# A change to a kernel

A Trainium2 kernel in raw Bass. Each change is traced through the code before it is run; then its result is given, and at the end why.

## The inputs

From the reference program:

~~~python
D_MODEL = 1024
BATCH = 1
SEQ = 512
DEPTH = 2
CHUNK = 64
N_MIXERS = 2
RWKV_HEAD = 64
RWKV_HEADS = D_MODEL // RWKV_HEAD
DECAY_LORA = 64
AAA_LORA = 64
MV_LORA = 32
GATE_LORA = 160
GN_EPS = 64e-5
CONV_WIDTH = 31
FFN_CONV_WIDTH = 3
D_FF = 2816
MEM_TOKENS = 256
XATTN_HEADS = 4
XATTN_HEAD_DIM = D_MODEL // XATTN_HEADS
NORM_EPS = 1e-6
LN_EPS = 1e-5
DEPTH_2 = 1
Q_BLOCK = 128
GLA_HEADS = 4
GLA_DK = 64
GLA_DV = 128
GLA_LOWRANK = 16
GLA_TAU = 16.0
FOX_HEADS = 8
FOX_HD = 64
CONV_W = 3
EPS = 1e-6
GLA_WIDTH = GLA_HEADS * GLA_DV
FOX_WIDTH = FOX_HEADS * FOX_HD
IN_SPLITS = (GLA_HEADS * GLA_DK, GLA_HEADS * GLA_DK, GLA_WIDTH, GLA_WIDTH, GLA_LOWRANK,
             FOX_WIDTH, FOX_WIDTH, FOX_WIDTH, FOX_HEADS, D_MODEL, D_MODEL)
IN_COLS = sum(IN_SPLITS)
IN_OFFSETS = tuple(int(v) for v in np.cumsum(IN_SPLITS)[:-1])
_drawn_inputs = setup_inputs
def setup_inputs(seed=0):
    out = dict(first_inputs(seed))
    for name, value in second_inputs(seed + 1).items():
        if name != "x":
            out[name + "_2"] = value
    return out
def setup_inputs(seed=0):
    import zlib
    import numpy as np
    out = dict(_drawn_inputs(seed))
    spreads = {}
    factors = {'mem_norm_g': 4.211,
     'norm_xattn_g': 6.365,
     'rwkv_w1': 2.908,
     'rwkv_w2': 2.832,
     'rwkv_ln_b': 3.326,
     'conv_b_in': 4.234,
     'conv_ln_b': 4.352,
     'conv_b_out': 2.736,
     'norm_mix_g_2': 3.566,
     'gla_alpha_b_2': 3.462,
     'gla_out_norm_g_2': 8.0,
     'fox_q_norm_g_2': 8.0,
     'fox_k_norm_g_2': 8.0,
     'gate_b_2': 3.801,
     'norm_ffn_g_2': 12.033,
     'conv_b_2': 16.646,
     'norm_final_g_2': 7.821}
    for name, (base, spread) in spreads.items():
        noise = np.random.default_rng([zlib.crc32(name.encode()), seed]).standard_normal(out[name].shape)
        drawn = base * np.exp(spread * noise) if base else spread * noise
        out[name] = __import__('jax').numpy.asarray(drawn.astype(out[name].dtype))
    for name, factor in factors.items():
        out[name] = (out[name] * factor).astype(out[name].dtype)
    return out
~~~

## The kernel

This version passes the check below. Parts that the changes do not touch are left out, as marked.

~~~python
from contextlib import ExitStack
import numpy as np
import concourse.bass as bass
from concourse import mybir
F32 = mybir.dt.float32
F32R = mybir.dt.float32r
ALU = mybir.AluOpType
ACT = mybir.ActivationFunctionType
AX = mybir.AxisListType
P = 128
D = 1024
KT = D // P
T = 512
# ... lines 14 to 16 left out
BLOCKS = 8
SLOTS = 4
CH = 64
NCH = T // CH
# ... lines 21 to 57 left out
def constants():
# ... lines 59 to 62 left out
    common = np.concatenate([f(s == t), np.ones((P, P), np.float32), f(same64)], 1)
# ... lines 64 to 69 left out
    scan = np.broadcast_to(f(np.arange(T) % CH != 0)[None, :], (P, T))
# ... lines 71 to 83 left out
    return {
        "c_common": common,
# ... lines 86 to 106 left out
class Plan:
    def __init__(self):
        self.total, self.first = {}, {}
    def take(self, stage, **counts):
        for what, n in counts.items():
            self.first[stage, what] = self.total.get(what, 0)
            self.total[what] = self.first[stage, what] + n
# ... lines 114 to 116 left out
    def __call__(self, stage, what):
        return self.first[stage, what]
def build_program(nc, dram):
# ... lines 120 to 173 left out
    with ctx:
        cursor = [2048]
        def size(shape):
            return 4 * int(np.prod(shape[1:]))
        def at(name, shape, dtype, offset):
            assert offset + size(shape) <= nc.sbuf_usable_end, (name, offset)
            return nc.alloc_sbuf_tensor_at(name, shape, dtype, offset=offset)
        def place(name, shape, dtype=F32):
            t = at(name, shape, dtype, cursor[0])
            cursor[0] += (size(shape) + 31) // 32 * 32
# ... lines 184 to 195 left out
        common = place("common", [P, 3 * P])
# ... lines 197 to 205 left out
        ident, ones, blk64 = (common[:, j * P:(j + 1) * P] for j in range(3))
# ... lines 207 to 214 left out
        seq = {n: place("seq_" + n, [P, 16, 4, CH]) for n in "wakr"}
        v_at = cursor[0]
        seq["v"] = place("seq_v", [P, 16, 4, CH])
# ... lines 218 to 233 left out
        def core(name, shape):
            r = next(r for r in room if r[0] + size(shape) <= r[1])
            r[0] += size(shape)
            return at("core_" + name, shape, F32, r[0] - size(shape))
        def both(name, shape):
            return [core(name + str(j), shape) for j in range(2)]
        TMA = core("tma", [P, 4, 384])
        TZ = core("tz", [P, 4, 256])
        TBK = both("tbk", [P, 4, 256])
        AR = both("ar", [P, 4, 192])
        BE = both("be", [P, 4, 192])
        c_core = core("consts", [P, CONST_COLS["c_core"]])
        BB, KB, VB = (core(n, [P, 4, P]) for n in ("bb", "kb", "vb"))
        XX, UU, SS = (core(n, [P, 4, P]) for n in ("x", "u", "s"))
        VT, AD, ND, T1, AO32, AO64 = (both(n, [P, 4, P]) for n in ("vt", "ad", "nd", "t1", "ao32", "ao64"))
        CC = both("c", [P, 4, CH])
# ... lines 250 to 318 left out
        psum = ctx.enter_context(nc.psum_tensor("psum", [P, 8, T], F32))
        bank = [psum[:, i, :] for i in range(8)]
# ... lines 321 to 373 left out
        PPE = numbered("AC", "N", "BE", "T")
        PV, PA = {"load": 1, "AC": 2, "N": 4, "BE": 6}, {"load": 1, "V": 2, "T": 4}
# ... lines 376 to 384 left out
        def _(sp):
            for j in range(4):
                sp.dma_start(xt[:, 2 * j:2 * j + 2, 1:T + 1], dram["x"][:, 2 * j:2 * j + 2, :]).then_inc(x_in[j], 16)
                if j == 1:
                    sp.dma_start(par[:, :], dram["par"]).then_inc(par_in, 16)
            sp.dma_start(common[:, :], dram["c_common"]).then_inc(common_in, 16)
            sp.dma_start(selk[:, :, :], dram["c_prep"].rearrange("p (k h) -> p k h", k=4)).then_inc(selk_in, 16)
            with sp.Fori(0, UNITS // SLOTS) as i:
                for s in range(SLOTS):
                    sp.wait_ge(split_done, i * SLOTS + s + 1)
                    sp.dma_start(raw[:, s, :], dram["weights"][i * SLOTS + s]).then_inc(raw_in[s], 16)
        @block.gpsimd
        def _(pool):
            pool.sem_inc(split_done, UC)
            with pool.Fori(0, UNITS // SLOTS) as i:
                for s in range(SLOTS):
                    pool.wait_ge(split_hi, i * SLOTS + s + 1)
                    pool.tensor_tensor(wl[:, s, :], raw[:, s, :], wh[:, s, :].bitcast(F32),
                                       ALU.subtract).then_inc(split_done, 1)
        @block.tensor
        def _(pe):
            pe.sem_inc(units_used, UC)
            pe.sem_inc(sq_used, SC)
            pe.sem_inc(core_pe, NCPE)
            pe.sem_inc(bonus_mm, SC)
            def product(out, slot, b, hi, lo, start, stop):
                w_h, w_l = wh[:, slot, b * P:(b + 1) * P], wl[:, slot, b * P:(b + 1) * P]
                pe.matmul(out, w_h, hi, start=start, stop=False)
                pe.matmul(out, w_h, lo, start=False, stop=False)
                return pe.matmul(out, w_l, hi, start=False, stop=stop)
            def split_unit(u):
                pe.wait_ge(split_done, u + 1 + UC)
            def free_bank(t):
                pe.wait_ge(evacuated, t + 1)
            def part(stage, k):
                pe.wait_ge(lo_ready, plan(stage, "split") + k + 1 + SC)
            def dense(stage, source, hi, lo, n=T, units=None, skip=0, also=None):
                u0, t0 = UNIT0[stage] + skip, plan(stage, "tile") + skip
                with pe.Fori(0, (units or dict(STREAM)[stage]) // SLOTS) as i:
                    for s in range(SLOTS):
                        split_unit(i * SLOTS + (u0 + s))
                        free_bank(i * SLOTS + (t0 + s))
                        for k in range(KT):
                            if s == 0:
                                part(source, k)
                            mm = product(bank[(t0 + s) % 4][:, 0:n], (u0 + s) % SLOTS, k,
                                         hi[:, k, 0:n], lo[:, k, 0:n], k == 0, k == KT - 1)
                        mm.then_inc(units_used, 1)
                        if also:
                            also(i, s)
            def tile(stage, j, source, hi, lo):
                u, t = UNIT0[stage] + j, plan(stage, "tile") + j
                split_unit(u)
                free_bank(t)
                for k in range(KT):
                    part(source, k)
                    ins = product(bank[t % 4][:, :], u % SLOTS, k, hi[:, k, :], lo[:, k, :], k == 0, k == KT - 1)
                ins.then_inc(units_used, 1)
            def norm_total(stage):
                pe.wait_ge(sq_used, plan(stage, "sq") + KT + SC)
                pe.matmul(bank[4][:, :], ones, rstd[:, :], start=True, stop=True).then_inc(sum_mm, 1)
            def down(stage, source, hi, lo):
                u0, t0 = UNIT0[stage], plan(stage, "tile")
                with pe.Fori(0, 2) as i:
                    for s in range(4):
                        free_bank(i * 4 + (t0 + s))
                        for k in range(FT):
                            j = 3 * s + k // BLOCKS
                            if k % BLOCKS == 0:
                                split_unit(i * 12 + (u0 + j))
                            if s == 0:
                                part(source, k)
                            mm = product(bank[(t0 + s) % 4][:, :], (u0 + j) % SLOTS, k % BLOCKS,
                                         hi[:, k, :], lo[:, k, :], k == 0, k == FT - 1)
                            if k % BLOCKS == BLOCKS - 1 or k == FT - 1:
                                mm.then_inc(units_used, 1)
            def norm_sum(stage, n=T):
                for k in range(KT):
                    pe.wait_ge(sq_ready, plan(stage, "sq") + k + 1)
                    pe.matmul(bank[4][:, 0:n], ones, sq[:, k % 2, 0:n], start=(k == 0),
                              stop=(k == KT - 1)).then_inc(sq_used, 1)
            pe.wait_ge(common_in, 16)
            norm_total("norm0")
            split_unit(0)
            for j, m in enumerate("wa"):
                free_bank(j)
                for k in range(KT):
                    part("mix" + m, k)
                    mm = product(bank[j][:, :], 0, k, mixh[j][:, k, :], mixl[j][:, k, :], k == 0, k == KT - 1)
                mm.then_inc(units_used if j else tile_full, 1)
            for j in range(2):
                split_unit(1 + j)
                free_bank(2 + j)
                for k in range(KT):
                    part("mixg", k)
                    mm = product(bank[2 + j][:, :], 1 + j, k, mixh[0][:, k, :], mixl[0][:, k, :],
                                 k == 0, k == KT - 1)
                mm.then_inc(units_used, 1)
            part("mid", 0)
            for stage in ("w2", "a2"):
                u, t0 = UNIT0[stage], plan(stage, "tile")
                split_unit(u)
                for j in range(KT):
                    free_bank(t0 + j)
                    product(bank[(t0 + j) % 4][:, :], u % SLOTS, j, midh[:, :], midl[:, :], True, True)\
                        .then_inc(units_used if j == KT - 1 else tile_full, 1)
            dense("k", "mixk", mixh[1], mixl[1])
            dense("r", "mixr", mixh[0], mixl[0], units=4)
            pe.wait_ge(selk_in, 16)
            def knorm_sum(i, s):
                for j in (2 * s, 2 * s + 1):
                    pe.wait_ge(sq_ready, plan("knorm", "sq") + j + 1)
                    pe.matmul(psum[0:8, 4 + j // 4, :], selk[:, j % 4, :], sq[:, j % 2, :], start=(j % 4 == 0),
                              stop=(j % 4 == 3)).then_inc(sq_used, 1)
            dense("r", "mixr", mixh[0], mixl[0], units=4, skip=4, also=knorm_sum)
            for j in range(KT):
                tile("v", j, "mixv", mixh[1], mixl[1])
                if j % 2 == 0:
                    pe.wait_ge(rn_ready, 1)
                    pe.wait_ge(bsel_in, 16)
                    for n in (j, j + 1):
                        if n >= 2:
                            pe.wait_ge(kk_ready, n - 1)
                        pe.matmul(bank[4 + n % 2][:, :], bsel[0:8, n % 4, :], bonus[0:8, n // 4, :], start=True,
                                  stop=True).then_inc(bsel_mm, 1)
                else:
                    for n in (j - 1, j):
                        pe.wait_ge(scan_ready, n + 1)
                        pe.matmul(psum[0:8, 6 + n // 4, :], selk[:, n % 4, :], sq[:, n % 2, :], start=(n % 4 == 0),
# ... lines 514 to 519 stand in the diff
                    pe.wait_ge(core_v, count(r, NCV, NCV + CV[what] + g))
                def seen_a(what, g):
                    pe.wait_ge(core_a, count(r, NCA, NCA + CA[what] + g))
                def each(step, count_=True):
                    for g in range(2):
                        for j, q in enumerate((2 * g, 2 * g + 1)):
# ... lines 526 to 533 stand in the diff
                    return mm(b[:, j * 256 + P:j * 256 + 256], ND[c][:, q, :], AD[c][:, q, :])
                def s3(o, g, j, q):
                    if j == 0:
                        seen_a("M2", g)
                    b = bank[o + n]
                    mm(b[:, j * 256:j * 256 + P], TMA[:, q, 256:384], T1[c][:, q, :])
                    mm(b[:, j * 256 + P:j * 256 + 256], TMA[:, q, 256:384], TMA[:, q, P:256])
                    return mm(bank[o + 2][:, j * P:(j + 1) * P], TMA[:, q, P:256], TMA[:, q, 256:384])
                def s4(o, g, j, q):
                    if j == 0:
                        seen_v("T2", g)
                        seen_a("M4", g)
                    b = bank[o + c]
                    mm(b[:, j * 256:j * 256 + P], TMA[:, q, 256:384], TMA[:, q, 0:P])
                    return mm(b[:, j * 256 + P:j * 256 + 256], TMA[:, q, P:256], TMA[:, q, 256:384])
                def s5(o, g, j, q):
                    if j == 0:
                        seen_v("T3", g)
                        seen_a("M8", g)
                    return mm(bank[o + n][:, j * P:(j + 1) * P], TMA[:, q, 256:384], TMA[:, q, 0:P])
# ... lines 554 to 560 stand in the diff
                        seen_a("TT", g)
                    b = bank[o + c]
                    mm(b[:, j * 256:j * 256 + P], TZ[:, q, 0:P], TZ[:, q, P:256])
                    return mm(b[:, j * 256 + P:j * 256 + 256], TZ[:, q, P:256], TZ[:, q, 0:P])
                def s8(o, g, j, q):
                    if j == 0:
                        seen_v("TZ", g)
                    return mm(bank[o + n][:, j * P:(j + 1) * P], AO64[c][:, q, :], TMA[:, q, 0:P])
                def sx(o, g, j, q):
                    x_ = bank[o + 2][:, j * P:(j + 1) * P]
                    mm(x_, AR[c][:, q, 0:P], SS[:, q, :], stop=False)
                    return mm(x_, BE[c][:, q, 0:P], VT[c][:, q, :], start=False)
                def s9(o, g, j, q):
                    if j == 0:
                        seen_a("Z", g)
                    return mm(bank[o + c][:, j * P:(j + 1) * P], TZ[:, q, 0:P], TZ[:, q, P:256])
                def su(o, g, j, q):
                    if j == 0:
                        seen_v("T64", g)
                        seen_a("X", g)
                    return mm(bank[o + n][:, j * P:(j + 1) * P], TMA[:, q, 0:P], XX[:, q, :])
                def y_d(o, j):
                    return bank[o + 2][:, j * CH:(j + 1) * CH], bank[o + c][:, j * P:(j + 1) * P]
                def sy(o, g, j, q):
                    y, d = y_d(o, j)
                    mm(y, SS[:, q, :], AR[c][:, q, P:192], start=(j == 0), stop=False)
                    mm(y, VT[c][:, q, :], BE[c][:, q, P:192], start=False, stop=False)
                    return mm(d, TBK[c][:, q, P:256], VT[c][:, q, :], start=(j == 0), stop=False)
                def sz(o, g, j, q):
                    if j == 0:
                        seen_a("U", g)
                    y, d = y_d(o, j)
                    mm(y, UU[:, q, :], CC[c][:, q, :], start=False, stop=(j == 1))
                    return mm(d, TBK[c][:, q, 0:P], UU[:, q, :], start=False, stop=(j == 1))
                pe.wait_ge(pro_v, count(r, NPV, NPV))
                pe.wait_ge(pro_a, count(r, NPA, NPA))
                each(s2)
                pe.wait_ge(core_v, count(r, NCV, NCV))
                pe.wait_ge(core_a, count(r, NCA, NCA))
                def more(what, *groups):
                    if not last:
                        prepare(r, 1, what, groups)
                each(s3)
                each(s4)
                more("AC", 0)
                each(s5)
                more("AC", 1)
                each(s6)
                more("N", 0)
                each(s7)
                more("N", 1)
                each(s8)
                more("BE", 0)
                each(sx)
                more("BE", 1)
                each(s9)
                more("T", 0, 1)
                each(su)
                each(sy, False)
                each(sz)
            def prepare(r, ahead, what, groups=(0, 1)):
                c = (parity(r) + ahead) % 2
                def ready(sem_, per, n):
                    pe.wait_ge(sem_, count(r, per, ahead * per + n))
                for g in groups:
                    b = bank[4 * g + 3]
                    if what == "AC":
                        ready(pro_v, NPV, PV["load"])
                        ready(pro_a, NPA, PA["load"])
                    elif what == "N":
                        ready(pro_v, NPV, PV["AC"] + g)
                    elif what == "BE":
                        ready(pro_a, NPA, PA["V"] + g)
# ... lines 634 to 649 stand in the diff
            with pe.Fori(0, 7) as i:
                core_round((i, 0))
                core_round((i, 1))
            core_round(14)
            core_round(15, last=True)
            pe.wait_ge(core_v, NCV * 17)
            pe.wait_ge(core_a, NCA * 17)
            for j in range(KT):
                u, t = UNIT0["g2"] + j // 4, plan("g2", "tile") + j
                part("gmid", 1)
                if j % 4 == 0:
                    split_unit(u)
                free_bank(t)
                for b in range(2):
                    mm_ = product(bank[t % 4][:, :], u % SLOTS, 2 * (j % 4) + b, gmidh[:, b, :], gmidl[:, b, :],
                                  b == 0, b == 1)
                mm_.then_inc(units_used if j % 4 == 3 else tile_full, 1)
            pe.wait_ge(cpost_in, 16)
            pe.wait_ge(evacuated, plan("g2", "tile") + 8 + UC)
            for k in range(KT + 2):
                if k < KT:
                    half, q = divmod(k, 4)
                    if k >= 2:
                        pe.wait_ge(post_v, k - 1)
                    pe.matmul(bank[k % 2][:, :], blk64, seq["r"][:, 8 * half:8 * half + 8, q, :], start=True, stop=True)
                    pe.matmul(bank[6 + k % 2][:, :], c_post[0:8, q, :], bonus[0:8, half, :],
                              start=True, stop=True).then_inc(mean_pe, 1)
                if k >= 2:
                    n = k - 2
                    pe.wait_ge(post_sq, n + 1)
                    if n >= 4:
                        pe.wait_ge(post_ln, n - 3)
                    pe.matmul(bank[2 + n % 4][:, :], blk64, sq[:, n % 2, :], start=True, stop=True).then_inc(var_pe, 1)
            pe.wait_ge(post_ln, KT)
            dense("o", "post", acth, actl, units=4)
            norm_sum("norm_mem0", MEM)
            dense("o", "post", acth, actl, units=4, skip=4)
            def values_by_token(l):
                for mt in range(2):
                    for c in range(2):
                        for j in range(4):
                            ins = pe.transpose(bank[4 + 2 * mt + c][:, j * P:(j + 1) * P],
                                               vals[:, 4 * c + j, mt * P:(mt + 1) * P], ident)
                        ins.then_inc(vt_mm, 1)
            def memory_side():
                dense("kv0", "norm_mem0", memh, meml, n=MEM, units=4)
                norm_sum("norm_x0")
                dense("kv0", "norm_mem0", memh, meml, n=MEM, units=12, skip=4)
                pe.wait_ge(rstd_ready, plan("norm_x0", "rstd") + 1)
                pe.wait_ge(evacuated, plan("kv0", "tile") + 16 + UC)
                values_by_token(0)
            def attention(l):
                def scores(h):
                    for tt in range(4):
                        for k in range(2):
                            ins = pe.matmul(bank[4 + tt // 2][:, (tt % 2) * MEM:(tt % 2 + 1) * MEM],
                                            query[:, 2 * h + k, tt * P:(tt + 1) * P], keys[:, 2 * h + k, :],
                                            start=(k == 0), stop=(k == 1))
                    ins.then_inc(sc_mm, 1)
                dense(f"q{l}", f"norm_x{l}", acth, actl, units=4)
                pe.wait_ge(vt_ready, 4 * (l + 1))
                pe.wait_ge(evacuated, plan(f"q{l}", "tile") + 2 + UC)
                scores(0)
                dense(f"q{l}", f"norm_x{l}", acth, actl, units=4, skip=4)
                pe.wait_ge(evacuated, plan(f"q{l}", "tile") + 8 + UC)
                pe.wait_ge(p_exp, 4 * l + 1)
                scores(1)
                for h in range(4):
                    n = 4 * l + h
                    pe.wait_ge(p_ready, n + 1)
                    if h:
                        pe.wait_ge(pt_v, n)
                        pe.wait_ge(pt_a, n)
                    for mt in range(2):
                        for tt in range(4):
                            ins = pe.transpose(bank[6 + mt][:, tt * P:(tt + 1) * P],
                                               prob[:, h % 2, tt, mt * P:(mt + 1) * P], ident)
                    ins.then_inc(pt_mm, 1)
                    if h < 2:
                        pe.wait_ge(p_exp, n + 2)
                        scores(h + 2)
                    pe.wait_ge(pt_v, n + 1)
                    pe.wait_ge(pt_a, n + 1)
                    for dt in range(2):
                        t = plan(f"heads{l}", "tile") + 2 * h + dt
                        free_bank(t)
                        for mt in range(2):
# ... lines 737 to 748 left out
            def convolution():
# ... lines 750 to 773 left out
                for k in range(KT):
                    pe.wait_ge(u_ready, k + 1)
                    ins = pe.matmul(bank[5][:, :], ones, ub[:, k, :], start=(k == 0), stop=(k == KT - 1))
# ... lines 777 to 784 left out
            def hybrid():
# ... lines 786 to 788 left out
                pe.matmul(bank[4][:, :], ones, acc_x[:, :], start=True, stop=True)
                pe.matmul(bank[5][:, :], ones, acc_y[:, :], start=True, stop=True).then_inc(sum_mm, 1)
# ... lines 791 to 795 left out
                for j in range(8):
# ... lines 797 to 799 left out
                    for k in range(4):
                        ins = pe.transpose(bank[4 + tt][:, k * P:(k + 1) * P],
                                           (gv if j < 4 else fv)[:, k, tt * P:(tt + 1) * P], ident)
# ... lines 803 to 812 left out
                def chunk_kv(c):
                    if c >= 4:
                        pe.wait_ge(kv_ready, c - 3)
                    r = slice(64 * (c % 2), 64 * (c % 2) + 64)
# ... lines 817 to 825 left out
                def gla_scores(h):
                    r, p = slice(64 * (h % 2), 64 * (h % 2) + 64), h // 2
                    if h >= 2:
                        pe.wait_ge(gla_scale, h - 1)
                    for tt in range(4):
                        t_ = slice(tt * P, (tt + 1) * P)
                        ins = pe.matmul(bank[4 + h % 2][:, t_], gqk[r, 2 + p, t_], gqk[r, p, t_], start=True, stop=True)
                    ins.then_inc(gs_mm, 1)
                def gla_head(h):
                    r, p = slice(64 * (h % 2), 64 * (h % 2) + 64), h // 2
# ... lines 836 to 842 left out
                    for c in range(1, NCH):
                        ins = pe.matmul(o[:, c * CH:(c + 1) * CH], states[r, c - 1, p, :],
                                        gqk[r, p, c * CH:(c + 1) * CH], start=False, stop=(c == NCH - 1))
                    ins.then_inc(go_mm, 1)
                def gla_sum(h):
                    pe.wait_ge(sq_ready, plan("gla", "sq") + h + 1)
                    pe.matmul(bank[4 + h % 2][:, :], ones, sq[:, h % 2, :], start=True, stop=True).then_inc(sq_used, 1)
# ... lines 850 to 853 left out
                for b in range(2):
                    for tt in range(2):
                        for p in range(2):
                            ins = pe.transpose(bank[6 + b][:, tt * 256 + p * P:tt * 256 + (p + 1) * P],
                                               gqk[:, 2 + p, (2 * b + tt) * P:(2 * b + tt + 1) * P], ident)
# ... lines 859 to 883 left out
                def fox_scores(h):
                    r, p = slice(64 * (h % 2), 64 * (h % 2) + 64), h // 2
                    for qt in range(4):
# ... lines 887 to 891 left out
                        ins = pe.matmul(bank[b][:, o + qt * P:o + n], ident, fmask, start=False, stop=True)
# ... lines 893 to 901 left out
                for h in range(8):
# ... lines 903 to 907 left out
                    for kt in range(4):
                        for qt in range(kt, 4):
                            b, o = ((0, 0), (1, 0), (2, 0), (2, 256))[kt]
                            ins = pe.transpose(bank[b][:, o + (qt - kt) * P:o + (qt - kt + 1) * P],
                                               fp[:, h % 2, FOX_OFF[qt] + kt * P:FOX_OFF[qt] + (kt + 1) * P], ident)
# ... lines 913 to 927 left out
                with pe.Fori(0, 2) as i:
# ... lines 929 to 951 left out
        def _(act):
# ... lines 953 to 970 left out
            def square(stage, source, n=T, ready=None):
                with act.Fori(0, KT // 2) as i:
# ... lines 973 to 988 left out
            def high_part(stage, to, n=T, count=KT, before=None, then=None):
# ... lines 990 to 992 left out
                with act.Fori(0, count // 2) as i:
# ... lines 994 to 1002 left out
            def tile_seq(name, rounds=2):
                u0, t0 = UNIT0[name], plan(name, "tile")
                with act.Fori(0, rounds) as i:
                    for s in range(4):
                        act.wait_ge(units_used, i * 4 + (u0 + s + 1 + UC))
                        hold()
                        act.activation(seq[name][:, bass.ds(i * 8, 8), s, :],
                                       bank_of(t0 + s)[:, :].rearrange("p (c t) -> p c t", t=CH),
                                       ACT.Identity).then_inc(evacuated, 1)
                        weight_high(u0 + s + SLOTS, i)
            def deltas(stage, buf, per, bias=None, skip=0, count=8):
                t0, x0 = plan(stage, "tile"), plan(stage, "x") + skip
                with act.Fori(0, count // 4) as i:
# ... lines 1016 to 1022 left out
            def deltas_normed(stage, buf, per, norm, gain=None, split=True, bias=None):
# ... lines 1024 to 1050 left out
                else:
                    with act.Fori(0, 2) as i:
# ... lines 1053 to 1066 left out
            with act.Fori(0, KT) as k:
# ... lines 1068 to 1091 left out
            for n in range(4):
# ... lines 1093 to 1096 left out
                for j in range(4 * (n % 2), 4 * (n % 2) + 4):
# ... lines 1098 to 1102 left out
                    act.activation(seq[to][:, 8 * half:8 * half + 8, q, :],
                                   bank_of(plan(stage, "tile") + j)[:, :].rearrange("p (c t) -> p c t", t=CH),
# ... lines 1105 to 1115 left out
            for s in range(4):
                for j in (2 * s, 2 * s + 1):
                    act.wait_ge(sq_used, plan("knorm", "sq") + j + 1)
                    act.activation(sq[:, j % 2, :].rearrange("p (c t) -> p c t", t=CH),
# ... lines 1120 to 1122 left out
                act.activation(seq["r"][:, 8:16, s, :], bank[s].rearrange("p (c t) -> p c t", t=CH),
# ... lines 1124 to 1129 left out
            for p in range(4):
                for j in (2 * p, 2 * p + 1):
                    act.wait_ge(units_used, UNIT0["v"] + j + 1 + UC)
                    act.activation(seq["v"][:, 8 * (j // 4):8 * (j // 4) + 8, j % 4, :],
                                   bank[j % 4].rearrange("p (c t) -> p c t", t=CH), ACT.Identity).then_inc(evacuated, 1)
# ... lines 1135 to 1148 left out
            def core_load(r, ahead):
# ... lines 1150 to 1154 left out
                for h in range(2):
                    p = slice(64 * h, 64 * h + 64)
                    act.activation(BB[p, :, p], seq["a"][p, it, :, :], ACT.Identity)
                    act.activation(VB[p, :, p], seq["v"][p, it, :, :], ACT.Identity)
                act.activation(AR[c][:, :, P:192], seq["r"][:, it, :, :], ACT.Identity).then_inc(pro_a, 1)
            def core_prepared(r, ahead, what, groups=(0, 1)):
                c = (parity(r) + ahead) % 2
                for g in groups:
                    b = bank[4 * g + 3]
                    if what == "V":
# ... lines 1165 to 1170 left out
            def core_round(r, last=False):
                c, n = parity(r), 1 - parity(r)
                def pe_step(what, g):
                    act.wait_ge(core_pe, count(r, NCPE, NCPE + CPE[what] + g))
                for g in range(2):
                    pe_step("M2", g)
                    act.activation(TMA[:, 2 * g:2 * g + 2, P:384], two(bank[4 * g + c]), ACT.Identity).then_inc(core_a, 1)
                for g in range(2):
                    pe_step("M4", g)
                    act.activation(TMA[:, 2 * g:2 * g + 2, P:256], two(bank[4 * g + n])[:, :, P:256], ACT.Identity)
                    act.activation(TMA[:, 2 * g:2 * g + 2, 256:384], two(bank[4 * g + 2][:, 0:256]),
                                   ACT.Identity).then_inc(core_a, 1)
                if not last:
                    core_load(r, 1)
                for g in range(2):
                    pe_step("M8", g)
                    act.activation(TMA[:, 2 * g:2 * g + 2, 256:384], two(bank[4 * g + c])[:, :, P:256],
                                   ACT.Identity).then_inc(core_a, 1)
                for g in range(2):
                    pe_step("TT", g)
                    act.activation(TZ[:, 2 * g:2 * g + 2, :], two(bank[4 * g + 2]), ACT.Identity).then_inc(core_a, 1)
                if not last:
                    core_prepared(r, 1, "V", [0])
                for what, to, b in (("Z", TZ[:, :, P:256], n), ("X", XX, 2)):
                    for g in range(2):
                        pe_step(what, g)
                        act.activation(to[:, 2 * g:2 * g + 2, :], two(bank[4 * g + b][:, 0:256]),
                                       ACT.Identity).then_inc(core_a, 1)
                    if what == "Z" and not last:
                        core_prepared(r, 1, "V", [1])
                if not last:
                    core_prepared(r, 1, "T")
                for g in range(2):
                    pe_step("U", g)
                    act.activation(UU[:, 2 * g:2 * g + 2, :], two(bank[4 * g + n][:, 0:256]),
                                   ACT.Identity).then_inc(core_a, 1)
                for g in range(2):
                    pe_step("Y", g)
                    hold()
                    act.activation(seq["r"][:, index(r), 2 * g:2 * g + 2, :], two(bank[4 * g + 2][:, 0:P]),
                                   ACT.Identity).then_inc(core_a, 1)
# ... lines 1212 to 1215 left out
            with act.Fori(0, 7) as i:
                core_round((i, 0))
                core_round((i, 1))
            core_round(14)
            core_round(15, last=True)
# ... lines 1221 to 1236 left out
            def post_ln_(k):
                act.wait_ge(var_pe, k + 1)
                act.activation(grs[:, k, :], bank[2 + k % 4][:, :], ACT.Ln, bias=b_gn, scale=1.0 / CH).then_inc(post_ln, 1)
            for k in range(KT):
# ... lines 1241 to 1244 left out
                act.activation(sq[:, k % 2, :].rearrange("p (c t) -> p c t", t=CH),
# ... lines 1246 to 1265 left out
            def evac(stage, to, func=ACT.Identity, n=T, count=None, skip=0, bias=None):
                u0, t0 = UNIT0[stage] + skip, plan(stage, "tile") + skip
                with act.Fori(0, (count or dict(STREAM)[stage]) // 4) as i:
# ... lines 1269 to 1319 left out
            def ffn(l):
# ... lines 1321 to 1324 left out
                with act.Fori(0, FT // 2) as i:
# ... lines 1326 to 1340 left out
            def convolution():
# ... lines 1342 to 1345 left out
                def gated(first, rounds):
                    u0, t0 = UNIT0["cin"] + 4 * first, plan("cin", "tile")
                    with act.Fori(0, rounds) as i:
# ... lines 1349 to 1364 left out
                def diagonals(k0, first=0):
                    for s in range(2):
                        for j in range(PETAPS):
                            ins = act.activation(diag[s][:, j, :], ident, ACT.Identity,
# ... lines 1369 to 1391 left out
                with act.Fori(0, KT // 2) as i:
# ... lines 1393 to 1409 left out
            def hybrid():
# ... lines 1411 to 1442 left out
                act.activation(le[:, :, :], le[:, :, :], ACT.Ln, bias=ones[:, 0:1]).then_inc(log_ready, 1)
# ... lines 1444 to 1521 left out
                for h in range(8):
# ... lines 1523 to 1527 left out
                    r, p = slice(64 * (h % 2), 64 * (h % 2) + 64), h // 2
# ... lines 1529 to 1536 left out
                with act.Fori(0, 2) as i:
# ... lines 1538 to 1559 left out
        def _(dve):
# ... lines 1561 to 1574 left out
            def normed(stage, source, gain, h=None, l=None, n=T):
                dve.wait_ge(rstd_ready, plan(stage, "rstd") + 1)
                with dve.Fori(0, KT // 2) as i:
# ... lines 1578 to 1583 left out
            def residual(stage, buf, skip=0, count=KT):
                t0 = plan(stage, "tile") + skip
                with dve.Fori(0, count // 2) as i:
# ... lines 1587 to 1590 left out
            def residual_normed(stage, buf, norm, gain, acc, col=0):
# ... lines 1592 to 1596 left out
                with dve.Fori(0, KT // 2) as i:
# ... lines 1598 to 1629 left out
            with dve.Fori(0, KT) as k:
# ... lines 1631 to 1635 left out
            def mix(m, name):
# ... lines 1637 to 1641 left out
                if name in "wagk":
                    with dve.Fori(0, KT // 2) as i:
# ... lines 1644 to 1652 left out
                with dve.Fori(0, KT // 2) as i:
# ... lines 1654 to 1684 left out
            def chunks(ap):
                return ap.rearrange("p (c t) -> p c t", t=CH)
            def cumulate(k):
                half, q = divmod(k, 4)
                c_, W_ = cs[:, k % 4, :], seq_tile("w", half, q)
                for c in range(NCH):
                    ins = dve.tensor_tensor_scan(c_[:, c * CH:(c + 1) * CH], ones[:, 0:CH],
# ... lines 1692 to 1717 left out
            def decays(p):
                for k in (2 * p, 2 * p + 1):
# ... lines 1720 to 1728 left out
                    ins = dve.tensor_scalar(plast[:, 8 * half:8 * half + 7, q],
                                            chunks(pp[:, s, :])[:, 0:7, CH - 1], 1.0, None, mul)
# ... lines 1731 to 1747 left out
            for b in (AR[0], AR[1], BB, KB, VB):
# ... lines 1749 to 1757 left out
            def core_load(r, ahead):
# ... lines 1759 to 1762 left out
                for h in range(2):
                    p = slice(64 * h, 64 * h + 64)
                    dve.tensor_scalar(AR[c][p, :, p], seq["w"][p, it, :, :], 1.0, None, mul)
                    ins = dve.tensor_scalar(KB[p, :, p], seq["k"][p, it, :, :], 1.0, None, mul)
                ins.then_inc(pro_v, 1)
            def core_prepared(r, ahead, what, groups=(0, 1)):
                c = (parity(r) + ahead) % 2
                for g in groups:
                    b, q = bank[4 * g + 3], slice(2 * g, 2 * g + 2)
                    dve.wait_ge(pro_pe, count(r, NPPE, ahead * NPPE + PPE[what] + g))
                    if what == "AC":
                        ac = two(b[:, 0:384])
                        chain.step(dve.tensor_tensor(ND[c][:, q, :], ac[:, :, 0:P], mask(m_n16, P), mul))
                        dve.tensor_tensor(CC[c][:, q, :], ac[:, :, P:192], mask(m_ac[:, P:192], CH), mul)
                        chain.wait()
                        dve.tensor_tensor(T1[c][:, q, :], ND[c][:, q, :], mask(ident, P), add).then_inc(pro_v, 1)
                    elif what == "N":
# ... lines 1780 to 1782 left out
                    else:
                        dve.tensor_tensor(BE[c][:, q, :], two(b[:, 0:384]), mask(m_ac, 192), mul).then_inc(pro_v, 1)
            def core_round(r, last=False):
                c, n = parity(r), 1 - parity(r)
                def pe_step(what, g):
                    dve.wait_ge(core_pe, count(r, NCPE, NCPE + CPE[what] + g))
                def act_done(what, g):
                    dve.wait_ge(core_a, count(r, NCA, NCA + CA[what] + g))
                def tt(g):
                    return TMA[:, 2 * g:2 * g + 2, 0:P]
# ... lines 1793 to 1803 left out
                def more(what, *groups):
                    if not last:
                        core_prepared(r, 1, what, groups)
                more("AC", 0)
# ... lines 1808 to 1810 left out
                more("AC", 1)
# ... lines 1812 to 1819 left out
                more("BE", 0)
                more("BE", 1)
# ... lines 1822 to 1833 left out
            for what in ("AC", "N", "BE"):
                core_prepared(0, 0, what)
            with dve.Fori(0, 7) as i:
                chain.enter(i, 8)
                core_round((i, 0))
                core_round((i, 1))
                chain.leave(7, 8)
            core_round(14)
            core_round(15, last=True)
            for k in range(KT):
                y_, v_ = (seq_tile(n, k // 4, k % 4) for n in "rv")
                dve.wait_ge(mean_pe, k + 1)
                dve.scalar_tensor_tensor(out=y_, in0=chunks(bank[k % 2]), scalar=-1.0 / CH, in1=y_, op0=mul, op1=add)
# ... lines 1847 to 1904 left out
            def ffn(l):
# ... lines 1906 to 1920 left out
                with dve.Fori(0, FT // 2) as i:
# ... lines 1922 to 1954 left out
            def convolution():
# ... lines 1956 to 1988 left out
                with dve.Fori(0, 2) as i:
# ... lines 1990 to 1998 left out
                with dve.Fori(0, KT) as k:
# ... lines 2000 to 2003 left out
                with dve.Fori(0, KT) as k:
                    dve.scalar_tensor_tensor(out=ub[:, k, :], in0=ub[:, k, :], scalar=pc("conv_ln_g", k),
                                             in1=rstd[:, :], op0=mul, op1=mul).then_inc(uc_ready, 1)
                with dve.Fori(0, KT // 2) as i:
                    lows("ln", acth, actl, i)
                residual_normed("cout", delta3, "norm_x1", None, [rstd])
            def norm_in_place(stage, gain):
                dve.wait_ge(rstd_ready, plan(stage, "rstd") + 1)
                with dve.Fori(0, KT) as k:
# ... lines 2013 to 2015 left out
            def hybrid():
# ... lines 2017 to 2040 left out
                with dve.Fori(0, KT) as k:
# ... lines 2042 to 2049 left out
                dve.tensor_copy(gdec[:, :, :], eb[:, :, :].rearrange("p a (c t) -> p a c t", t=CH)[:, :, :, CH - 1])\
# ... lines 2051 to 2055 left out
                for c in range(NCH - 1):
# ... lines 2057 to 2060 left out
                    for h in range(2):
                        r, m = slice(64 * h, 64 * h + 64), slice(P * h, P * h + P)
# ... lines 2063 to 2140 left out
                with dve.Fori(0, KT // 2) as i:
# ... lines 2142 to 2152 left out
            def ffn2(scaled):
                t0, v0, g0 = plan("up2", "tile"), plan("up2", "val"), plan("up2", "split")
                with dve.Fori(0, FT // 2) as i:
# ... lines 2156 to 2192 left out
def units_of(w):
    k, n = w.shape
    assert k == BLOCKS * P
    return w.reshape(BLOCKS, P, n // P, P).transpose(2, 1, 0, 3).reshape(n // P, P, BLOCKS * P)
def blocks_of(blocks):
    blocks = list(blocks) + [np.zeros((P, P), np.float32)] * (-len(blocks) % BLOCKS)
    a = np.stack(blocks).reshape(-1, BLOCKS, P, P)
    return a.transpose(0, 2, 1, 3).reshape(-1, P, BLOCKS * P)
def padded(w, rows, cols, r0=0):
    out = np.zeros((rows, cols), np.float32)
    out[r0:r0 + w.shape[0], :w.shape[1]] = w
# ... lines 2204 to 2210 left out
def pack(i):
# ... lines 2212 to 2242 left out
    for n, c in STREAM:
        assert stream[n].shape[0] == c, (n, stream[n].shape)
    vec = lambda a: np.asarray(a, np.float32).reshape(-1, P).T
    taps = lambda a, n: np.asarray(a, np.float32).reshape(a.shape[0], n, P).transpose(2, 1, 0).reshape(P, -1)
# ... lines 2247 to 2264 left out
    assert par.shape == (P, NPAR), par.shape
# ... lines 2266 to 2269 left out
def kernel(**inputs):
# ... lines 2271 to 2274 left out
    dram = {n[3:]: nc.dram_tensor(n, a.shape, F32, kind="ExternalInput").ap() for n, a in arrays.items()}
# ... lines 2276 to 2280 left out
~~~

## The check

Each version is built for the chip and then run in the instruction-level simulator with its race detector on. The run must end, and the outputs must be finite and agree with the reference within bounds. A version can fail by a data race, a semaphore race, a deadlock, NaN or inf, wrong values, a read of memory that it has not written, or a refusal by the build. The simulator fills memory that was never written with NaN and refuses most reads of bytes that still belong to an earlier tile.

## Change 1, to the kernel above

~~~diff
--- before.py
+++ after.py
@@ -514,6 +514,13 @@
                                   stop=(n % 4 == 3)).then_inc(bonus_mm, 1)
             pe.wait_ge(prep_done, 4 + 1)
             pe.wait_ge(evacuated, plan("v", "tile") + 8 + UC)
+            def by_head(out, lhsT, rhs, start=True, stop=True):
+                for h in range(2):
+                    p = slice(CH * h, CH * h + CH)
+                    blocks = rhs.shape[1] == P
+                    ins = pe.matmul(out[p, p] if blocks else out[p, :], lhsT[p, p],
+                                    rhs[p, p] if blocks else rhs[p, :], start=start, stop=stop)
+                return ins
             def core_round(r, last=False):
                 c, n = parity(r), 1 - parity(r)
                 def seen_v(what, g):
@@ -526,8 +533,7 @@
                             ins = step(4 * g, g, j, q)
                         if count_:
                             ins.then_inc(core_pe, 1)
-                def mm(out, lhsT, rhs, start=True, stop=True):
-                    return pe.matmul(out, lhsT, rhs, start=start, stop=stop)
+                mm = by_head
                 def s2(o, g, j, q):
                     b = bank[o + c]
                     mm(b[:, j * 256:j * 256 + P], AD[c][:, q, :], ND[c][:, q, :])
@@ -554,7 +560,7 @@
                 def s6(o, g, j, q):
                     if j == 0:
                         seen_v("T4", g)
-                    pe.transpose(bank[o + 2][:, j * 256:j * 256 + P], TMA[:, q, 0:P], ident)
+                    mm(bank[o + 2][:, j * 256:j * 256 + P], TMA[:, q, 0:P], ident)
                     return mm(bank[o + 2][:, j * 256 + P:j * 256 + 256], AO32[c][:, q, :], TMA[:, q, 0:P])
                 def s7(o, g, j, q):
                     if j == 0:
@@ -634,16 +640,16 @@
                     else:
                         ready(pro_v, NPV, PV["BE"] + g)
                     for j, q in enumerate((2 * g, 2 * g + 1)):
-                        if what == "AC":
-                            ins = pe.matmul(b[:, j * 192:(j + 1) * 192], BB[:, q, :], AR[c][:, q, :], start=True, stop=True)
-                        elif what == "BE":
-                            ins = pe.matmul(b[:, j * 192:(j + 1) * 192], KB[:, q, :], AR[c][:, q, :], start=True, stop=True)
+                        if what in ("AC", "BE"):
+                            keys_ = BB if what == "AC" else KB
+                            by_head(b[:, j * 192:j * 192 + P], keys_[:, q, :], AR[c][:, q, 0:P])
+                            ins = by_head(b[:, j * 192 + P:(j + 1) * 192], keys_[:, q, :], AR[c][:, q, P:192])
                         elif what == "N":
-                            pe.matmul(b[:, j * P:(j + 1) * P], AR[c][:, q, 0:P], BB[:, q, :], start=True, stop=True)
-                            ins = pe.transpose(b[:, 256 + j * P:256 + (j + 1) * P], VB[:, q, :], ident)
+                            by_head(b[:, j * P:(j + 1) * P], AR[c][:, q, 0:P], BB[:, q, :])
+                            ins = by_head(b[:, 256 + j * P:256 + (j + 1) * P], VB[:, q, :], ident)
                         else:
-                            pe.transpose(b[:, j * 256:j * 256 + P], BB[:, q, :], ident)
-                            ins = pe.transpose(b[:, j * 256 + P:j * 256 + 256], KB[:, q, :], ident)
+                            by_head(b[:, j * 256:j * 256 + P], BB[:, q, :], ident)
+                            ins = by_head(b[:, j * 256 + P:j * 256 + 256], KB[:, q, :], ident)
                     ins.then_inc(pro_pe, 1)
             for what in ("AC", "N", "BE", "T"):
                 prepare(0, 0, what)
~~~

### Trace

**Step 1. The hunks in order.**
- Hunk 1 adds `by_head(out, lhsT, rhs, start, stop)`. It issues two matmuls with `p` = 0:64 and 64:128. The output is `out[p, p]` if `rhs.shape[1] == P`, else `out[p, :]`.
- Hunk 2 sets `mm = by_head` inside `core_round`. It touches s2 to s9, sx, su, sy and sz, on banks o+c, o+n and o+2 with o = 0 or 4.
- Hunk 3 turns the transpose in s6 into `mm(..., TMA, ident)` on bank o+2.
- Hunk 4 rewrites `prepare`. AC, N, BE and T go through `by_head` on `b = bank[4 * g + 3]`, so banks 3 and 7. AC and BE become a 128-column and a 64-column product.
- No semaphore, buffer, wait or count changes.

**Step 2. Are the new operands legal?** For h = 0, `lhsT[p, p]` starts at partition 0 with K = 64 and M = 64, and the output starts at partition 0. For h = 1, both operands and the output start at partition 64. The Trainium skill's TensorE page takes the row tile from the operand start and the column tile from the output start, at 0/32/64/96, so (0,0) and (64,64) are legal. N is 64 columns, inside one bank. `ident` is `common[:, 0:P]` with shape [128, 128], so `blocks` is true. `AR[c][:, q, P:192]`, `BE[c][:, q, P:192]` and `CC[c][:, q, :]` have 64 columns, so `blocks` is false and `out[p, :]` is used with `y` of 64 columns. Every shape fits.

**Step 3. Do the two halves collide in one bank?** They are different row tiles, and they write partitions 0:64 and 64:128 of one bank. The PSUM page's measured collision is in one bank and one 32-partition quadrant, while its quoted vendor text warns about different row tiles in a bank. The quadrants here are disjoint, {0,1} against {2,3}. All the instructions are on TensorE's queue, whose matmuls complete in order. The vendor's broader wording leaves some residue on a chip, but no printed line puts both tiles in one quadrant.

**Step 4. Accumulation flags.** In sx, `mm(x_, AR, SS, stop=False)` starts on both halves, then the BE product uses `start=False`. The h = 1 start clears only quadrants 2 and 3, so it leaves the h = 0 bits alone. In sy, `start=(j == 0)` clears the bank per half. At j = 1 the columns j*64 (y) and j*128 (d) have clear bits and are overwritten. sz then adds with `start=False`. The columns written in sy and sz are the same diagonal ones. The flags hold.

**Step 5. Arithmetic of the diagonal blocks.** `BB[p, :, p]`, `VB[p, :, p]`, `AR[c][p, :, p]` and `KB[p, :, p]` are the only parts loaded into columns 0:128 of those buffers, so the old 128-column products were block-diagonal. `lhsT[p,p]` against `ident[p,p]` gives the transposed block. Every TensorE consumer in the round and in `prepare` goes through `by_head`, so only diagonal blocks are consumed. The values in `y` agree with the old ones.

**Step 6. Semaphores.** `ins` is the h = 1 matmul, the last issued, and `then_inc` stays on it. Matmuls complete in program order, so one increment still covers both halves. `core_pe` and `pro_pe` counts stay at one per group and q where they were. This closes.

**Step 7. What do the evacuations read?** The readers were not narrowed. DVE in AC has `ac = two(b[:, 0:384])` and `tensor_tensor(ND[c][:, q, :], ac[:, :, 0:P], mask(m_n16, P), mul)`, which is 128 columns on 128 partitions per q. For q-index 0 that is columns 0:128 of the bank. `by_head` now writes only rows 0:64 × columns 0:64 and rows 64:128 × columns 64:128 there. The old `pe.matmul(b[:, j * 192:(j + 1) * 192], ...)` wrote all of it, zeros included. The question is who wrote the two off-diagonal quarters before the first such read.

**Step 8. Previous writers of each bank, first trip.** Banks 0 to 3 were filled whole by `product(bank[j][:, :], ...)` and `dense`. Bank 4 was filled by `norm_total`, and banks 4 and 5 by `pe.matmul(bank[4 + n % 2][:, :], bsel[...])` with 128 output partitions. Their off-diagonals are stale but finite. Banks 6 and 7 have, in the printed lines before the core, only `pe.matmul(psum[0:8, 6 + n // 4, :], selk[...], ...)`, which covers partitions 0 to 7. For n = 4..7 that is bank 7, all 512 columns, 8 partitions.

So in `prepare(0, 0, "AC")` with g = 1 and b = bank[7], after the products for j = 0, rows 8:64 × columns 64:128 and rows 64:128 × columns 0:64 have never been written. The same holds for columns 256:320 and 192:256 of j = 1. `core_prepared(0, 0, "AC")` then waits for `pro_pe` and reads all of them. Left-out VectorE or ScalarE lines could fill bank 7. The printed code gave them no reason, because the old matmuls wrote full outputs.

**Step 9. Does the mask hide it?** `m_n16` multiplies, and NaN × 0 is NaN, so a zero in the mask would not clear a NaN. `T1` then adds `ident` and would not clear it either. On this ground the mask does not hide it.

**Step 10. Later trips.** BE reads `two(b[:, 0:384])` of bank 7 at full width too. In round 0, M4 on ACT reads `two(bank[4 * g + 2][:, 0:256])`; for g = 1 that is bank 6, of which s3 wrote only diagonals, a second unwritten read. In a middle round (r = 7) and the last (r = 15) the off-diagonals are still never produced, so the same bytes are read each time.

**Step 11. Does it reach an output?** `y` is 64 columns, fully written, and evacuated from `bank[4 * g + 2][:, 0:P]`. The `CC` source `ac[:, :, P:192]` and BE's columns P:192 are fully written. Elementwise evacuations keep the bad data in off-diagonal positions that `by_head` skips. The final output might therefore be finite and right, but the reads of unwritten PSUM are themselves failures under the check.

**Step 12. Weighing.** Shapes, flags, collisions and counts close. The fault certain on every schedule by the printed lines is DVE's read of `two(bank[7][:, 0:384])` in the first AC preparation, over quarters that no printed write covers. The forecast is a failure as a read of memory never written, with NaN as the nearest other name. A pass remains possible only if the unconsumed reads are tolerated or an unseen line fills banks 6 and 7.

Verdict before the run: it reads memory that it has not written, or goes out of bounds (chance of passing: 20 in 100).

### Result

The version read memory that it had not written, or went out of bounds.

~~~text
RuntimeError: Attempt to read data for psum tensor psum (id: 1) accessed memory that's partially uninitialized
~~~

## Trying a fix

Steps 7 to 10 found it: psum tensor psum, "partially uninitialized", fits the 128-column reads of bank 7 and bank 6, where `by_head` writes only diagonal blocks. A repair can give both banks a full first write. TensorE can supply it from `BB`, whose off-diagonals are zero, once both loads are seen.

~~~diff
--- before.py
+++ after.py
@@ -652,4 +652,8 @@
                             ins = by_head(b[:, j * 256 + P:j * 256 + 256], KB[:, q, :], ident)
                     ins.then_inc(pro_pe, 1)
+            pe.wait_ge(pro_v, count(0, NPV, PV["load"]))
+            pe.wait_ge(pro_a, count(0, NPA, PA["load"]))
+            for b in (6, 7):
+                pe.matmul(bank[b][:, :], ident, BB[:, :, :], start=True, stop=True)
             for what in ("AC", "N", "BE", "T"):
                 prepare(0, 0, what)
~~~

Each fill writes 128 partitions and 512 columns, and later diagonal writes leave its zeros in place. Banks 0 to 5 already had full writes. The waits repeat those of the first AC preparation, so no count changes. Bank 6 is now written earlier than in round 0; its old bonus sums are likely read before the loads, but those lines are left out. Stale finite off-diagonals in the other banks stay unconsumed. A pass is likely. Chance of passing: 80 in 100.

The patched version passed the check.

The run confirms that full first writes of banks 6 and 7 end the refused reads, and it raised no race over the earlier write of bank 6; the patched version was not run on a chip. The patch cures the fault and keeps every narrowed product. "its zeros in place" is false for j = 1 of AC: those quarters, in columns 192:320 of bank 7, get `BB`'s diagonal blocks. That `BB` is zero elsewhere was a guess at left-out lines.

## Why change 1 failed

The deciding rule is the check's: no read of unwritten memory. In the unchanged kernel, full-width matmuls and transposes wrote the skipped quarters, with zeros, before each full-width evacuation. On a chip the PSUM page says data persists from earlier kernels; stale quarters appear unconsumed, so only the checker objects to these reads, as far as the printed lines show (not run).

The trace in hindsight. The forecast was right. Step 8 decided it, by listing the earlier writers of banks 6 and 7, and step 7 had set the unnarrowed read against the two 64 × 64 blocks. Step 10 is false in one place: "the same bytes are read each time" suggests that no quarter is ever produced. From round 0 on, `sy` writes `y` to columns 0:128 of bank 6 on all 128 partitions, so those quarters are written before the next M4 read. In bank 7 the N products cover the j = 1 quarters before BE reads them, and the last round skips `prepare`. Of the columns that M4, AC and BE read, only the quarters in columns 128:256 of bank 6 and in columns 0:128 of bank 7 were never produced, apart from partitions 0 to 7, which the earlier `selk` products wrote. Step 10 also leaves out TT, which reads bank 6 at full width, with the off-diagonal quarters of columns 256:512 unwritten by s6. Step 4 calls all the columns of sy and sz diagonal, which fits `d` only; its verdict on the flags stands. Step 6 miscounts: both increments stand outside the loop over q, so there is one per group, not one per group and q; the counts are unchanged all the same. Steps 8 and 11 rested partly on left-out lines; the results settle that banks 6 and 7, taken together, held unwritten quarters, but the message names no bank and the patch fills both. Step 3's doubt about row tiles sharing a bank stays open for the chip.

To carry over. When matmuls are narrowed to diagonal blocks while the evacuations keep full width, list for each PSUM bank who wrote the skipped quarters before the first read, on every partition.
